# A change to a kernel

A Trainium2 kernel in Tile for eight cores. Each change is traced through the code before it is run; then its result is given, and at the end why.

## The inputs

From the reference program:

~~~python
D_MODEL = 2048
BATCH = 1
SEQ = 256
DEPTH = 1
GRID_W = 64
CTX_LEN = 256
N_MOD = 9
D_FF = 5504
A_HEADS = 8
A_HEAD_DIM = 128
A_DIM = A_HEADS * A_HEAD_DIM
A_CHUNK = 128
ROWS_PER_CHUNK = A_CHUNK // GRID_W
SSD_HEADS = 16
SSD_HEAD_DIM = 64
SSD_DIM = SSD_HEADS * SSD_HEAD_DIM
SSD_GROUPS = 2
SSD_HPG = SSD_HEADS // SSD_GROUPS
SSD_STATE = 128
SSD_CHUNK = 128
CONV_W = 5
XBC_DIM = SSD_DIM + 2 * SSD_GROUPS * SSD_STATE
MIX_DIM = A_DIM + SSD_DIM
IN_COLS = 2 * A_DIM + SSD_DIM + XBC_DIM + 2 * SSD_HEADS
EPS = 1e-6
kernel_name = 'hybrid_gmlp_ssd_macaron_prefix_block'
_first_inputs = setup_float32
_narrow_inputs = setup_float32
~~~

The reference program's inputs, by name, type and shape, before any split over the cores:

~~~text
x: bfloat16 [1, 256, 2048]
c: bfloat16 [1, 2048]
ctx: bfloat16 [1, 256, 2048]
c_ctx: bfloat16 [2048]
w_mod: bfloat16 [1, 2048, 18432]
b_mod: bfloat16 [1, 18432]
norm_ffn1: bfloat16 [1, 2048]
ffn1_w_gate: bfloat16 [1, 2048, 5504]
ffn1_w_up: bfloat16 [1, 2048, 5504]
ffn1_w_down: bfloat16 [1, 5504, 2048]
norm_mix: bfloat16 [1, 2048]
w_in: bfloat16 [1, 2048, 4640]
conv_w: bfloat16 [1, 5, 1536]
conv_b: bfloat16 [1, 1536]
dt_bias: bfloat16 [1, 2, 16]
a_log: bfloat16 [1, 2, 16]
d_skip: bfloat16 [1, 16]
ssd_norm_g: bfloat16 [1, 1024]
gmlp_norm_g: bfloat16 [1, 1024]
gmlp_norm_b: bfloat16 [1, 1024]
gmlp_w_s: bfloat16 [1, 8, 128, 128]
gmlp_b_s: bfloat16 [1, 8, 128]
w_out: bfloat16 [1, 2048, 2048]
norm_ffn2: bfloat16 [1, 2048]
ffn2_w_gate: bfloat16 [1, 2048, 5504]
ffn2_w_up: bfloat16 [1, 2048, 5504]
ffn2_w_down: bfloat16 [1, 5504, 2048]
norm_final: bfloat16 [2048]
~~~

## The kernel

This version passes the check below. Parts that the changes do not touch are left out, as marked.

~~~python
from contextlib import ExitStack
import concourse.bass as bass
import concourse.tile as tile
from concourse import mybir
BF = mybir.dt.bfloat16
U16 = mybir.dt.uint16
F32 = mybir.dt.float32
AF = mybir.ActivationFunctionType
OP = mybir.AluOpType
AX = mybir.AxisListType
ALL = ("core_a", "core_b", "hbm")
EPS = 1e-6
D = 2048
FF = 688
NSEM = 40
def input_shard_spec():
    return {
        "x": (None, None, ALL),
        "ctx": (None, None, ALL),
        "norm_ffn1": (None, ALL),
        "norm_mix": (None, ALL),
        "norm_ffn2": (None, ALL),
# ... lines 23 to 39 left out
def kernel(tc, ins, outs):
    nc = tc.nc
    with (
        tc.sbuf_pool(name="sb", bufs=1) as sb,
        tc.sbuf_pool(name="dn", bufs=1) as dn,
        tc.psum_pool(name="ps", bufs=1) as ps,
    ):
        with tc.manual_schedule(), ExitStack() as stack:
            _body(tc, nc, ins, outs[0], sb, ps, dn, stack)
def _body(tc, nc, ins, out, sb, ps, dn, stack):
    V, S, G, T, Y = nc.vector, nc.scalar, nc.gpsimd, nc.tensor, nc.sync
    def t(shape, dtype, name, **kw):
        return sb.tile(shape, dtype, name=name, **kw)
    doff = [0]
    def td(shape, dtype, name):
        n = 1
        for z in shape[1:]:
            n *= z
        n = (n * (2 if dtype == BF else 4) + 31) // 32 * 32
        o = doff[0]
        doff[0] += n
        assert doff[0] <= 24576, (name, doff[0])
        return dn.tile(shape, dtype, name=name, offset=o)
    def keep_warm(n, src):
        pw = ps.tile([128, 256], F32, name="warm", tag="tr", bufs=2)
        for _ in range(n):
            T.matmul(pw[:], idb[:], src, start=True, stop=True)
    def pmm(shape=(128, 512), dtype=F32, name="mm"):
        return ps.tile(list(shape), dtype, name=name, tag="mm", bufs=4)
    def psm(shape, dtype=F32, name="sm"):
        return ps.tile(list(shape), dtype, name=name, tag="sm", bufs=2)
    def ptr(shape, dtype=BF, name="tr"):
        return ps.tile(list(shape), dtype, name=name, tag="tr", bufs=2)
    SS0 = [t([128, 8, 2], F32, f"SS0{w}") for w in range(2)]
    H = [t([128, 8, 516], BF, f"H{j}") for j in range(2)]
    RS = [[t([128, 8, 256 + 4 * h], BF, f"RS{h}{j}") for j in range(2)] for h in range(2)]
    XG = [[H[j][:, :, 258:514] for j in range(2)], [H[j][:, :, 0:256] for j in range(2)]]
    SSQ = [t([128, 8, 2], F32, f"SSQ{h}") for h in range(2)]
    SH3 = t([128, 8, 4], BF, "SH3")
    SH6 = t([128, 8, 4], BF, "SH6")
    VST = t([128, 8, 4], F32, "VST")
    SSG = t([128, 8, 2], F32, "SSG")
    SSQ2 = t([128, 8, 2], F32, "SSQ2")
    shared = [*SS0, *H, *RS[0], *RS[1], *SSQ, SH3, SH6, VST, SSG, SSQ2]
    A2 = [H[0][:, :, 0:256], H[0][:, :, 258:514], H[1][:, :, 0:256], H[1][:, :, 258:514], RS[0][0][:], RS[0][1][:]]
    AO, SO = RS[0]
    X2G = [RS[1][0][:, :, 0:256], RS[1][1][:, :, 0:256]]
    FIN = RS[1]
    cc = stack.enter_context(tc.collective(replica_groups=[list(range(8))], shared_outs=[z[:] for z in shared], sems=NSEM))
    chain = []
    def dep(a, b):
        tc.add_manual_dep(a.ins, b.ins.name, mybir.DependencyInfo(mybir.DependencyClass.Sync, mybir.DependencyReason.DATA), reason="order")
    def ld(out_, in_, after=None, lag=3):
        i = Y.dma_start(out=out_, in_=in_)
        if len(chain) >= lag:
            dep(i, chain[-lag])
        if after is not None:
            dep(i, after)
        chain.append(i)
        return i
    def ld3(dst, src, n, after=None):
        step = 16 // n
        for k in range(0, 16, step):
            ld(dst[:, k : k + step], src[:, k : k + step], after)
    stA = t([128, 8, 256], BF, "stA", tag="snd", bufs=2)
    stB = t([128, 8, 256], BF, "stB", tag="snd", bufs=2)
    xtok = stA[:, 0:4, :]
    crow = t([32, 128], BF, "crow")
    prow = t([64, 128], BF, "prow")
    V.memset(prow[:], 0.0)
    wrm = t([128, 16], F32, "wrm")
    V.memset(wrm[:], 0.0)
    S.dma_start(out=xtok[:, 0:2, :], in_=ins["x"][0].rearrange("(b p) d -> p b d", p=128))
    pid = Y.partition_id()
    G.dma_start(out=crow[0:16, :], in_=ins["c"][0].rearrange("(k p) -> k p", p=128))
    G.dma_start(out=crow[16:32, :], in_=ins["c_ctx"].rearrange("(k p) -> k p", p=128))
    S.activation(wrm[:], wrm[:], AF.Silu)
    gate1 = t([128, 16, FF], BF, "gate1", tag="gate")
    up1 = t([128, 16, FF], BF, "up1", tag="up")
    gv1 = ins["ffn1_w_gate"][0].rearrange("(kb p) n -> p kb n", p=128)
    alg = t([128, 4], BF, "alg")
    pidg = G.partition_id()
    pidv = V.partition_id()
    bm = ins["b_mod"][0].rearrange("(k n) -> k n", k=9)
    wmv = ins["w_mod"][0].rearrange("(kb p) n -> p kb n", p=128)
    def load_wmod(k, after=None, halves=None):
        if halves is not None:
            for q in range(2):
                ld(halves[q], wmv[:, 8 * q : 8 * q + 8, bass.ds(pid * 256 + k * 2048, 256)], after)
            return halves
        wm = sb.tile([128, 16, 256], BF, name=f"wm{k}", tag="wm", bufs=2)
        ld3(wm, wmv[:, :, bass.ds(pid * 256 + k * 2048, 256)], 2, after)
        return wm
    wm = {}
    wm[1] = load_wmod(1)
    Y.dma_start(out=prow[18:20, :], in_=ins["norm_ffn1"][0].rearrange("(j p) -> j p", p=128))
    Y.dma_start(out=alg[:], in_=ins["a_log"][0].rearrange("a b -> (a b)").partition_broadcast(128))
    uv1 = ins["ffn1_w_up"][0].rearrange("(kb p) n -> p kb n", p=128)
    gv2 = ins["ffn2_w_gate"][0].rearrange("(kb p) n -> p kb n", p=128)
    uv2 = ins["ffn2_w_up"][0].rearrange("(kb p) n -> p kb n", p=128)
    def load_w(wt, src):
        for a, b in ((0, 344), (344, FF)):
            ld3(wt[:, :, a:b], src[:, :, a:b], 2)
    idf = t([128, 128], F32, "idf")
    onf = t([128, 128], F32, "onf")
    LE = t([128, 128], F32, "LE")
    GE = t([128, 128], F32, "GE")
    LT = t([128, 128], F32, "LT")
    GT = t([128, 128], F32, "GT")
# ... lines 149 to 159 left out
    def late_params():
# ... lines 161 to 164 left out
        G.dma_start(out=prw2[8:9, :], in_=ins["gmlp_norm_b"][:, :])
        grp = pidg // 4
        coff = [pidg * 128, grp * 128 + 1024, grp * 128 + 1280]
        for i in range(3):
            G.dma_start(out=prw2[10 + 6 * i : 15 + 6 * i, :], in_=ins["conv_w"][0][:, bass.ds(coff[i], 128)])
            G.dma_start(out=prw2[15 + 6 * i : 16 + 6 * i, :], in_=ins["conv_b"][:, bass.ds(coff[i], 128)])
        for h in range(2):
            G.dma_start(out=dsk[64 * h : 64 * h + 64, :], in_=ins["d_skip"][:, h : h + 1].partition_broadcast(64))
# ... lines 173 to 185 left out
    if True:
        nsem = [0]
        def bcast(dst, src, pattern="R p f -> S p R f", a2a=False):
            sem = cc.sems[nsem[0]]
            nsem[0] += 1
            kw = {"rearrange": pattern} if a2a else {"repeat": pattern}
            inc = cc.remote_dma_broadcast_einops(dst, src, remote_sem=sem, **kw)
            cc.wait_inc(sem, inc, acquire=[dst])
        def rstd_cols(dst, src_sum, n, scale):
            G.tensor_scalar(dst, src_sum, scale, EPS, op0=OP.mult, op1=OP.add)
            G.tensor_tensor(out=dst, in0=dst, in1=mhalf[:, 0:n], op=OP.pow)
        ssq0 = t([128, 4], F32, "ssq0")
        junk = t([128, 256], F32, "junk")
        def stream_stats(w):
            for i in range(2 * w, 2 * w + 2):
                q_ = S.activation(junk[:], xtok[:, i, :], AF.Square, accum_out=ssq0[:, i : i + 1])
            bcast(SS0[w][:], ssq0[:, 2 * w : 2 * w + 2])
            return q_
        def stream_cols(w):
            p_ = ptr([128, 2, 256])
            for j in range(2):
                for i in range(2):
                    T.transpose(p_[:, j, i * 128 : i * 128 + 128], xtok[:, 2 * w + i, j * 128 : j * 128 + 128], idb[:])
            V.tensor_copy(xT[:, :, 256 * w : 256 * w + 256], p_[:])
# ... lines 210 to 224 left out
        def early_columns():
            p_ = ptr([128, 64])
            T.transpose(p_[:], prow[:], idb[0:64, 0:64])
            V.tensor_copy(pcol[:, 0:20], p_[:, 0:20])
        bmc = pcol[:, 0:18].rearrange("p (j k) -> p k j", j=2)
        modc = t([128, 9, 2, 2], F32, "modc")
        def mod_done(k, pm):
            V.tensor_tensor(out=modc[:, k], in0=pm[:], in1=bmc[:, k, :].unsqueeze(2).to_broadcast([128, 2, 2]), op=OP.add)
# ... lines 233 to 246 left out
        def scale_cols(i, k):
            V.tensor_scalar(Ac[:, i], modc[:, k], 1.0, None, op0=OP.add)
            g = pcol[:, 18 + 2 * i : 20 + 2 * i]
            V.tensor_tensor(out=Ac[:, i], in0=Ac[:, i], in1=g.unsqueeze(2).to_broadcast([128, 2, 2]), op=OP.mult)
        rc0 = t([128, 4], F32, "rc0")
        def normalise(w):
            rs0 = t([128, 2], F32, "rs0", bufs=2)
            V.tensor_reduce(out=rs0[:], in_=SS0[w][:].rearrange("p r f -> p f r"), axis=AX.X, op=OP.add)
            rstd_cols(rc0[:, 2 * w : 2 * w + 2], rs0[:], 2, 1.0 / D)
            for i in range(2 * w, 2 * w + 2):
                V.tensor_scalar(xn[:, i, :], xtok[:, i, :], rc0[:, i : i + 1], None, op0=OP.mult)
            p_ = ptr([128, 2, 256])
            for j in range(2):
                for i in range(2):
                    T.transpose(p_[:, j, i * 128 : i * 128 + 128], xn[:, 2 * w + i, j * 128 : j * 128 + 128], idb[:])
            return p_
# ... lines 263 to 272 left out
        hs = [[stB[:, 4 + 2 * w + j, :] for j in range(2)] for w in range(2)]
        def modulate(w, src):
            for j in range(2):
                i = V.tensor_scalar(hs[w][j], src[j], Ac[:, 0, j, w : w + 1], modc[:, 0, j, w : w + 1], op0=OP.mult, op1=OP.add)
                bcast(XG[1 - w][j], hs[w][j])
            return i
# ... lines 279 to 288 left out
        def tail_pack(gt, ut, nm):
            tl = t([128, 16, 112], BF, nm, tag="tailw")
            G.memset(tl[:, :, 48:64], 0.0)
            G.tensor_copy(tl[:, :, 0:48], gt[:, :, 640:688])
            G.tensor_copy(tl[:, :, 64:112], ut[:, :, 640:688])
            return tl
# ... lines 295 to 298 left out
        def act1_of(f):
            return act1[:, f, :] if f < 5 else act1t[:]
        def kblocks():
            return [(j, R) for j in range(2) for R in range(8)]
        HS = [slice(256, 512), slice(0, 256)]
        HW = [1, 0]
        def glu1(h, f, gs, us, n):
            sg = t([128, 256], F32, "sg", tag="k2", bufs=2)
            S.activation(sg[0:n, :], gs, AF.Silu)
            V.tensor_tensor(out=act1_of(f)[0:n, HS[h]], in0=us, in1=sg[0:n, :], op=OP.mult)
        def gu1_pair(h):
            pq4 = [pmm([128, 256]) for _ in range(4)]
            for i, wt in enumerate((gate1, up1)):
                ko = [[(j, R) for R in range(8)] for j in range(2)] if i == 0 else [[(j, R) for R in range(4 * q, 4 * q + 4) for j in range(2)] for q in range(2)]
                for q in range(2):
                    for f in range(2):
                        for n, (j, R) in enumerate(ko[q]):
                            T.matmul(pq4[2 * f + i][:], wt[:, 2 * R + j, f * 128 : f * 128 + 128], XG[h][j][:, R, :], start=q == 0 and n == 0, stop=q == 1 and n == 7)
            for f in range(2):
                glu1(h, f, pq4[2 * f][:], pq4[2 * f + 1][:], 128)
        def gu1_f(h, f, mid=None):
            pg, pu = pmm([128, 256]), pmm([128, 256])
            for wt, pp in ((gate1, pg), (up1, pu)):
                if wt is up1 and mid is not None:
                    mid()
                for n, (j, R) in enumerate(kblocks()):
                    T.matmul(pp[:], wt[:, 2 * R + j, f * 128 : f * 128 + 128], XG[h][j][:, R, :], start=n == 0, stop=n == 15)
            glu1(h, f, pg[:], pu[:], 128)
        def gu1_trio(h, mid):
            pl = [[pmm([128, 256]) for _ in range(3)], None]
            for i, wt in enumerate((gate1, up1)):
                if i:
                    pl[1] = [psm([128, 256]), psm([128, 256]), pmm([128, 256])]
                for q in range(2):
                    for f in range(2, 5):
                        for n, (j, R) in enumerate((j, R) for R in range(4 * q, 4 * q + 4) for j in range(2)):
                            T.matmul(pl[i][f - 2][:], wt[:, 2 * R + j, f * 128 : f * 128 + 128], XG[h][j][:, R, :], start=q == 0 and n == 0, stop=q == 1 and n == 7)
                        if i and q:
# ... lines 337 to 339 left out
        def gu1_tail(h):
            pt = pmm([128, 256])
            for n, (j, R) in enumerate(kblocks()):
                T.matmul(pt[0:112, :], tail1[:, 2 * R + j, :], XG[h][j][:, R, :], start=n == 0, stop=n == 15)
            glu1(h, 5, pt[0:48, :], pt[64:112, :], 48)
# ... lines 345 to 351 left out
        def context_input():
            pcx = normalise(1)
            V.tensor_copy(xnT[:, :, 256:512], pcx[:])
            return modulate(1, [xnT[:, j, 256:512] for j in range(2)])
        mids = []
        gu1_trio(1, lambda: mids.append(context_input()))
# ... lines 358 to 369 left out
        wdt = t([128, 16, 32], BF, "wdt")
        wi = t([128, 5, 16, 128], BF, "wi")
        IXS, IB, IC, IZ, IU = range(5)
        o1, o2, o3 = 2048, 3072, 4608
        ld(wdt[:], wiv[:, :, o3 : o3 + 32])
        ld3(wv[:, :, 0:128], wiv[:, :, bass.ds(pid * 128 + 1024, 128)], 2)
        ld3(wi[:, IB], wiv[:, :, bass.ds(grpy * 128 + (o2 + 1024), 128)], 2)
        gate2 = t([128, 16, FF], BF, "gate2", tag="gate")
        up2 = t([128, 16, FF], BF, "up2", tag="up")
        def later_columns():
            p_ = ptr([128, 64])
            T.transpose(p_[:], prw2[:], idb[0:64, 0:64])
            V.tensor_copy(pcol[:, 20:46], p_[:, 2:28])
            for i in range(3):
                for tap in range(5):
                    G.tensor_scalar(cdg[:, i, tap, :], idf[:], pcol[:, 28 + 6 * i + tap : 29 + 6 * i + tap], None, op0=OP.mult)
            V.tensor_copy(dskf[:], dsk[:])
            V.tensor_scalar(ddg[:], idb[:], dskf[:], None, op0=OP.mult)
            p_ = ptr([128, 128])
            T.transpose(p_[:], wsr[:], idb[:])
            V.tensor_copy(wsT[:], p_[:])
        def spatial_bias():
            pw = psm([128, 128])
            T.matmul(pw[:], onb[:], wsT[:], start=True, stop=True)
            V.scalar_tensor_tensor(T2[:], pw[:], pcol[:, 26:27], bsr[:], op0=OP.mult, op1=OP.add)
        def half_bias():
            for i in range(3):
                V.tensor_scalar(hcb[:, i : i + 1], pcol[:, 33 + 6 * i : 34 + 6 * i], 0.5, None, op0=OP.mult)
        cdg = t([128, 3, 5, 128], BF, "cdg")
        dskf = t([128, 1], F32, "dskf")
        ddg = t([128, 128], BF, "ddg")
        wsT = t([128, 128], BF, "wsT")
        T2 = t([128, 128], F32, "T2")
        hcb = t([128, 3], F32, "hcb")
        G2 = t([128, 2, 2], F32, "G2")
        x1 = [[t([128, 256], F32, f"x1_{h}{j}") for j in range(2)] for h in range(2)]
        sq = [[t([128, 256], BF, f"sq_{h}{j}") for j in range(2)] for h in range(2)]
        def down1(h, j):
            snd = t([128, 8, 256], BF, "snd", bufs=2)
            for s2 in range(4):
                if j == 0 and s2 == 0:
                    pds = [pmm([128, 256]) for _ in range(2)]
                    last = 4 if h == 0 else 5
                    early = [f for f in range(6) if f != last]
                    for f, q in [(f, q) for q in range(2) for f in early] + [(last, 0), (last, 1)]:
                        T.matmul(pds[q][:], d1[:, f, 256 * q : 256 * q + 128], act1_of(f)[:, HS[h]], start=f == 0, stop=f == last)
                    V.tensor_copy(snd[:, 0, :], pds[0][:])
                    S.copy(snd[:, 1, :], pds[1][:])
                    continue
                pd = pmm([128, 2, 256])
                for q in range(2):
                    blk = 2 * (2 * s2 + q) + j
                    for f in range(6):
                        T.matmul(pd[:, q, :], d1[:, f, blk * 128 : blk * 128 + 128], act1_of(f)[:, HS[h]], start=f == 0, stop=f == 5)
                if s2 % 2 == 0:
                    V.tensor_copy(snd[:, 2 * s2 : 2 * s2 + 2, :], pd[:])
                else:
                    S.copy(snd[:, 2 * s2 : 2 * s2 + 2, :], pd[:])
            bcast(RS[h][j][:, :, 0:256], snd[:], "R p S f -> S p R f", a2a=True)
        def resid1(h, j):
            w = HW[h]
            pr = t([128, 256], F32, "rsum", tag="k1", bufs=4)
            V.tensor_reduce(out=pr[:], in_=RS[h][j][:, :, 0:256].rearrange("p r f -> p f r"), axis=AX.X, op=OP.add)
            V.scalar_tensor_tensor(x1[h][j][:], pr[:], G2[:, j, w : w + 1], xT[:, j, HS[h]], op0=OP.mult, op1=OP.add)
            xg = t([128, 256], BF, "xg", bufs=2)
            V.tensor_scalar(xg[:], x1[h][j][:], Ac[:, 1, j, w : w + 1], None, op0=OP.mult)
            bcast(XG[h][j], xg[:])
            S.activation(sq[h][j][:], x1[h][j][:], AF.Square)
        def resid1b(h):
            pq = psm([128, 2])
            for tb in range(2):
                for j in range(2):
                    T.matmul(pq[:, tb : tb + 1], sq[h][j][:, tb * 128 : tb * 128 + 128], onb[:, 0:1], start=j == 0, stop=j == 1)
            sqs = t([128, 2], F32, "sqs", bufs=2)
            i = V.tensor_copy(sqs[:], pq[:])
            bcast(SSQ[h][:], sqs[:])
            return i
        gu1_pair(0)
        down1(1, 0)
        down1(1, 1)
        mod_cols(2)
        wm[3] = load_wmod(3)
        mod_cols(4)
        ld3(wi[:, IC], wiv[:, :, bass.ds(grpy * 128 + (o2 + 1280), 128)], 2)
        ld3(wi[:, IXS], wiv[:, :, bass.ds(pid * 128 + o2, 128)], 2)
        wm[5] = load_wmod(5)
        ld3(wi[:, IU], wiv[:, :, bass.ds(pid * 128, 128)], 2)
        ld3(wi[:, IZ], wiv[:, :, bass.ds(pid * 128 + o1, 128)], 2)
        later_columns()
        half_bias()
# ... lines 460 to 465 left out
        for d_ in range(2):
            V.tensor_copy(wv[:, :, 128 + 2 * d_ : 130 + 2 * d_], wdt[:, :, bass.ds(pidv * 2 + 16 * d_, 2)])
        wm[7] = load_wmod(7, halves=[RS[1][q][:, :, 0:256] for q in range(2)])
        def shift3():
            mod_cols(3)
            s3 = t([128, 4], BF, "s3")
            V.tensor_copy(s3[:], modc[:, 3].rearrange("p j w -> p (j w)"))
            bcast(SH3[:], s3[:])
        gu1_f(0, 3, shift3)
        def row_diag(rc, n, nm):
            dg = t([128, n, 128], F32, "dg" + nm, tag="k2" if n > 2 else "k1", bufs=2 if n > 2 else 4)
            for i in range(n):
                V.tensor_scalar(dg[:, i, :], idf[:], rc[:, i : i + 1], None, op0=OP.mult)
            return dg
        def row_bcast(dg, n, outs_):
            pb_ = psm([128, n, 128])
            for i in range(n):
                T.matmul(pb_[:, i, :], onf[:], dg[:, i, :], start=True, stop=True)
            for o, sc in outs_:
                if sc is None:
                    S.copy(o, pb_[:].rearrange("p a b -> p (a b)"))
                else:
                    S.activation(o, pb_[:].rearrange("p a b -> p (a b)"), AF.Copy, scale=sc)
        def sum_cores(src, n, nm):
            o = t([128, n], F32, nm)
            V.tensor_reduce(out=o[:], in_=src.rearrange("p r f -> p f r"), axis=AX.X, op=OP.add)
            return o
        rcol = [None, None]
        rball = t([128, 512], F32, "rball")
        def mixstats(h):
            sm_ = sum_cores(SSQ[h][:], 2, f"ssum{h}")
            rcol[h] = t([128, 2], F32, f"rcol{h}")
            rstd_cols(rcol[h][:], sm_[:], 2, 1.0 / D)
        def mixrow(h, dg):
            row_bcast(dg, 2, [(rball[:, 256 * HW[h] : 256 * HW[h] + 256], None)])
        resid1b(1)
        gu1_tail(0)
        gu1_f(0, 4)
        mixstats(1)
        dgm1 = row_diag(rcol[1], 2, "m1")
        load_w(gate2, gv2)
        down1(0, 0)
        mixrow(1, dgm1)
        bwi = t([128, 5, 2], F32, "bwi")
        def shift_cols(i):
            pb = psm([128, 2])
            for n, (j, R) in enumerate(kblocks()):
                T.matmul(pb[:], wi[:, i, 2 * R + j, :], SH3[:, R, 2 * j : 2 * j + 2], start=n == 0, stop=n == 15)
            V.tensor_copy(bwi[:, i, :], pb[:])
        for j in range(2):
            V.tensor_copy(H[j][:, :, 256:258], SH3[:, :, 2 * j : 2 * j + 2])
        shift_cols(IB)
        bv = t([128, 132], F32, "bv")
        bdc = t([128, 4], F32, "bdc")
        pb = psm([128, 4])
        for n, (j, R) in enumerate(kblocks()):
            T.matmul(pb[:], SH3[:, R, 2 * j + 1 : 2 * j + 2].to_broadcast([128, 128]), wv[:, 2 * R + j, 128:132], start=n == 0, stop=n == 15)
        V.tensor_tensor(out=bdc[:], in0=pb[:], in1=dtb[:], op=OP.add)
        pb = psm([128, 132])
        for n, (j, R) in enumerate(kblocks()):
            T.matmul(pb[:], SH3[:, R, 2 * j : 2 * j + 1].to_broadcast([128, 128]), wv[:, 2 * R + j, :], start=n == 0, stop=n == 15)
        V.tensor_copy(bv[:], pb[:])
        V.tensor_tensor(out=bv[:, 128:132], in0=bv[:, 128:132], in1=dtb[:], op=OP.add)
        shift_cols(IXS)
        hbz = t([128, 1], F32, "hbz")
        down1(0, 1)
        resid1(0, 0)
        def proj(i):
            pp = ps.tile([128, 257], F32, name="pz", tag="tr", bufs=2) if i == IZ else pmm([128, 257])
            for n, (j, R) in enumerate(kblocks()):
                T.matmul(pp[:], wi[:, i, 2 * R + j, :], H[j][:, R, 0:257], start=n == 0, stop=n == 15)
            if i == IZ:
                V.tensor_scalar(hbz[:], pp[:, 256:257], 0.5, None, op0=OP.mult)
            else:
                V.tensor_copy(bwi[:, i, 0:1], pp[:, 256:257])
            return pp
        def proj2(i, mid=None):
            pp = pmm([128, 512])
            for n, (j, R) in enumerate(kblocks()):
                if n == 8 and mid is not None:
                    mid()
                T.matmul(pp[:].rearrange("p (w n) -> p w n", w=2), wi[:, i, 2 * R + j, :], H[j][:, R, :].rearrange("p (w n) -> p w n", w=2)[:, :, 0:256], start=n == 0, stop=n == 15)
            return pp
        def pad(pp, i):
            tmp = t([128, 256], F32, "ctmp", bufs=2)
            V.tensor_tensor(out=tmp[:], in0=pp[:, 0:256], in1=rball[:, 0:256], op=OP.mult)
            pt_ = t([128, 2, 260], BF, "cpad", bufs=2)
            G.memset(pt_[:, 0, 0:2], 0.0)
            G.memset(pt_[:, 0, 258:260], 0.0)
            V.tensor_scalar(pt_[:, 0, 2:258], tmp[:], bwi[:, i, 0:1], None, op0=OP.add)
            return pt_
        def pad2(pp, i):
            tmp = t([128, 512], F32, "ctmp2", tag="k2", bufs=2)
            V.tensor_tensor(out=tmp[:], in0=pp[:], in1=rball[:], op=OP.mult)
            pt_ = t([128, 2, 260], BF, "cpad", bufs=2)
            G.memset(pt_[:, :, 0:2], 0.0)
            G.memset(pt_[:, :, 258:260], 0.0)
            if i == IXS:
                S.activation(pt_[:, 0, 2:258], tmp[:, 0:256], AF.Identity, bias=bwi[:, i, 0:1])
            else:
                V.tensor_scalar(pt_[:, 0, 2:258], tmp[:, 0:256], bwi[:, i, 0:1], None, op0=OP.add)
            V.tensor_scalar(pt_[:, 1, 2:258], tmp[:, 256:512], bwi[:, i, 1:2], None, op0=OP.add)
            return pt_
        def silu_tanh(dst, src, hbias):
            th = t([128, 256], F32, "th", bufs=2)
            hf = t([128, 256], F32, "hf", tag="k1", bufs=4)
            S.activation(th[:], src, AF.Tanh, bias=hbias, scale=0.5)
            S.activation(hf[:], src, AF.Identity, bias=hbias, scale=0.5)
            V.scalar_tensor_tensor(dst, th[:], 1.0, hf[:], op0=OP.add, op1=OP.mult)
        def conv(pt_, i):
            pc = pmm([128, 256])
            for tap in range(5):
                T.matmul(pc[:], cdg[:, i, tap, :], pt_[:, 0, tap : tap + 256], start=tap == 0, stop=tap == 4)
            o = td([128, 256], BF, f"cv{i}")
            silu_tanh(o[:], pc[:], hcb[:, i : i + 1])
            return o
        def conv2(pt_, i):
            pc = pmm([128, 512])
            for tap in range(5):
                T.matmul(pc[:].rearrange("p (w n) -> p w n", w=2), cdg[:, i, tap, :], pt_[:, :, tap : tap + 256], start=tap == 0, stop=tap == 4)
            return pc
        def silu2(pc, i):
            o = td([128, 512], BF, f"cv{i}")
            for w in range(2):
                ws = slice(256 * w, 256 * w + 256)
                S.activation(o[:, ws], pc[:, ws], AF.Silu, bias=pcol[:, 33 + 6 * i : 34 + 6 * i])
            return o
        def tokmajor(src):
            p__ = ptr([128, 4, 128])
            for tb in range(4):
                T.transpose(p__[:, tb, :], src[:, tb * 128 : tb * 128 + 128], idb[:])
            return p__
        def softplus_a(raw, h):
            dts = t([128, 2, 4], F32, f"dts{h}")
            S.activation(dts[:], raw[:], AF.Softplus)
            a = t([128, 2, 4], F32, f"aa{h}")
            V.tensor_tensor(out=a[:], in0=dts[:], in1=negA[:].unsqueeze(1).to_broadcast([128, 2, 4]), op=OP.mult)
            return dts, a
        rawx = t([128, 2, 4], F32, "rawx")
        gvt = td([128, 2, 128], F32, "gvt")
        vst = t([128, 4], F32, "vst")
        pv = []
        for tb in range(2):
            pp = pmm([128, 132])
            for n, (j, R) in enumerate(kblocks()):
                T.matmul(pp[:], XG[1][j][:, R, tb * 128 : tb * 128 + 128], wv[:, 2 * R + j, :], start=n == 0, stop=n == 15)
            pv.append(t([128, 132], F32, "pv", bufs=2))
            V.scalar_tensor_tensor(pv[tb][:], pp[:], rcol[1][:, tb : tb + 1], bv[:], op0=OP.mult, op1=OP.add)
            V.tensor_copy(rawx[:, tb, :], pv[tb][:, 128:132])
        dtx, ax = softplus_a(rawx, 1)
        resid1(0, 1)
        pC = proj(IC)
        ptC = pad(pC, IC)
        E = [td([128, 4, 128], BF, f"E{c}") for c in range(2)]
        EA = [td([128, 4, 128], BF, f"EA{c}") for c in range(2)]
        pe = psm([128, 5, 4])
        T.matmul(pe[:, 0:2, 0:2], LE[:], ax[:, :, 0:2], start=True, stop=True)
        T.matmul(pe[:, 0:2, 2:4], GE[:], ax[:, :, 2:4], start=True, stop=True)
        T.matmul(pe[:, 2:4, :], onf[:], ax[:], start=True, stop=True)
        T.matmul(pe[:, 4, 0:2], GT[:], ax[:, 0, 0:2], start=True, stop=True)
        T.matmul(pe[:, 4, 2:4], LT[:], ax[:, 1, 2:4], start=True, stop=True)
        pacs = []
        for c in range(2):
            pac = pmm([128, 4, 128])
            pacs.append(pac)
            for i in range(4):
                T.matmul(pac[:, i, :], ax[:, c, i : i + 1].to_broadcast([128, 128]), (LE if i < 2 else GE)[:], start=True, stop=True)
        acol = t([128, 2, 4], F32, "acol")
        V.tensor_copy(acol[:], pe[:, 0:2, :])
        dwx = t([128, 3, 4], F32, "dwx")
        S.activation(dwx[:], pe[:, 2:5, :], AF.Exp)
        dx, wx = dwx[:, 0:2, :], dwx[:, 2, :]
        for c in range(2):
            sg_ = t([128, 4, 128], F32, "seg", tag="k2", bufs=2)
            for i in range(4):
                V.tensor_scalar(sg_[:, i, :], pacs[c][:, i, :], acol[:, c, i : i + 1], 0.0, op0=OP.subtract, op1=OP.min)
            S.activation(EA[c][:], pacs[c][:], AF.Exp)
            S.activation(E[c][:], sg_[:], AF.Exp)
        def mask_decays():
            for c in range(2):
                for i in range(4):
                    V.scalar_tensor_tensor(E[c][:, i, :], E[c][:, i, :], dtx[:, c, i : i + 1], (LE if i < 2 else GE)[:], op0=OP.mult, op1=OP.mult)
        for d_ in range(2):
            V.tensor_tensor(out=wx[:, 2 * d_ : 2 * d_ + 2], in0=wx[:, 2 * d_ : 2 * d_ + 2], in1=dtx[:, d_, 2 * d_ : 2 * d_ + 2], op=OP.mult)
        pu = proj(IU)
        sqc = resid1b(0)
        wo = t([128, 16, 256], BF, "wo", tag="wm", bufs=2)
        ld3(wo, ins["w_out"][0].rearrange("(kb p) n -> p kb n", p=128), 2, sqc)
        h6 = [t([128, 8, 256], BF, "h6", tag="snd", bufs=2) for _ in range(2)]
        wm[6] = load_wmod(6, halves=[z[:] for z in h6])
        load_w(up2, uv2)
        cx = conv(ptC, IC)
        mixstats(0)
        for tb in range(2):
            S.activation(gvt[:, tb, :], pv[tb][:, 0:128], AF.Gelu, accum_out=vst[:, 2 * tb : 2 * tb + 1])
            S.activation(junk[:, 0:128], gvt[:, tb, :], AF.Square, accum_out=vst[:, 2 * tb + 1 : 2 * tb + 2])
        bcast(VST[:], vst[:])
        pz = proj(IZ)
        ut = t([128, 256], F32, "ut", tag="k1", bufs=4)
        V.tensor_tensor(out=ut[:], in0=pu[:, 0:256], in1=rball[:, 0:256], op=OP.mult)
        gu = td([128, 256], F32, "gu")
        S.activation(gu[:], ut[:], AF.Gelu, bias=bwi[:, IU, 0:1])
        zt = t([128, 256], F32, "zt", tag="k1", bufs=4)
        V.tensor_tensor(out=zt[:], in0=pz[:, 0:256], in1=rball[:, 0:256], op=OP.mult)
        dgm0 = row_diag(rcol[0], 2, "m0")
        zs = td([128, 256], F32, "zs")
        raw = t([128, 2, 4], F32, "rawc")
        for tb in range(2):
            pp = psm([128, 4])
            for n, (j, R) in enumerate(kblocks()):
                T.matmul(pp[:], XG[0][j][:, R, tb * 128 : tb * 128 + 128], wv[:, 2 * R + j, 128:132], start=n == 0, stop=n == 15)
            V.scalar_tensor_tensor(raw[:, tb, :], pp[:], rcol[0][:, tb : tb + 1], bdc[:], op0=OP.mult, op1=OP.add)
        silu_tanh(zs[:], zt[:], hbz[:])
        zsg = td([128, 256], F32, "zsg")
        EC = [td([128, 4, 128], BF, f"EC{c}") for c in range(2)]
# ... lines 681 to 683 left out
        we = t([128, 2, 4], F32, "wec")
        pX = proj2(IXS, lambda: mixrow(0, dgm0))
        V.tensor_scalar(zsg[:], zs[:], pcol[:, 24:25], None, op0=OP.mult)
        vs = sum_cores(VST[:], 4, "vsum")
        mu = t([128, 2], F32, "mu")
        var = t([128, 2], F32, "var")
# ... lines 690 to 692 left out
        V.tensor_tensor(out=m2[:], in0=mu[:], in1=mu[:], op=OP.mult)
# ... lines 694 to 699 left out
        for tb in range(2):
            V.tensor_scalar(vn[:, tb, :], gvt[:, tb, :], mu[:, tb : tb + 1], rv[:, tb : tb + 1], op0=OP.subtract, op1=OP.mult)
        ptX = pad2(pX, IXS)
        we2 = [t([128, 2, 4], F32, f"we2{c}") for c in range(2)]
        def ctx_decays():
            pe = psm([128, 2, 4])
            for tb in range(2):
                T.matmul(pe[:, tb, 0:2], GT[:], ac[:, tb, 0:2], start=True, stop=tb == 1)
                if tb == 0:
                    T.matmul(pe[:, tb, 0:2], onf[:], ac[:, 1, 0:2], start=False, stop=True)
                T.matmul(pe[:, tb, 2:4], LT[:], ac[:, tb, 2:4], start=True, stop=tb == 0)
                if tb == 1:
                    T.matmul(pe[:, tb, 2:4], onf[:], ac[:, 0, 2:4], start=False, stop=True)
            S.activation(we[:], pe[:], AF.Exp)
            S.activation(wrm[:, 1:2], wrm[:, 0:1], AF.Silu)
        pB = proj2(IB, ctx_decays)
        pcX = conv2(ptX, IXS)
        cvX = silu2(pcX, IXS)
        ptB = pad2(pB, IB)
        pm_ = pmm([128, 256])
        for tb in range(2):
            T.matmul(pm_[:, tb * 128 : tb * 128 + 128], vn[:, tb, :], wsT[:], start=True, stop=True)
        pcB = conv2(ptB, IB)
        cvB = silu2(pcB, IB)
        V.tensor_tensor(out=we[:], in0=we[:], in1=dtc[:], op=OP.mult)
        for c in range(2):
            own, far = slice(2 * c, 2 * c + 2), slice(2 - 2 * c, 4 - 2 * c)
            V.tensor_copy(we2[c][:, :, own], we[:, :, own])
            V.tensor_tensor(out=we2[c][:, :, far], in0=we[:, :, far], in1=dx[:, 1 - c, far].unsqueeze(1).to_broadcast([128, 2, 2]), op=OP.mult)
        sT = t([128, 256], F32, "sT", tag="k1", bufs=4)
        for tb in range(2):
            V.scalar_tensor_tensor(sT[:, tb * 128 : tb * 128 + 128], pm_[:, tb * 128 : tb * 128 + 128], pcol[:, 25:26], T2[:], op0=OP.mult, op1=OP.add)
        ao = t([128, 256], BF, "ao")
        V.tensor_tensor(out=ao[:], in0=sT[:], in1=gu[:], op=OP.mult)
        bcast(AO[:], ao[:])
        pxt = tokmajor(cvX)
        xtk = td([128, 2, 128], BF, "xtk")
# ... lines 737 to 756 left out
        M = E
        pPs = []
        def b_products():
            pbt = tokmajor(cvB)
            S.copy(btk[:], pbt[:])
            for c in range(2):
                tk = slice(c * 128, c * 128 + 128)
                pPs.append(psm([128, 128]))
                T.matmul(pPs[c][:], cvB[:, tk], cx[:, tk], start=True, stop=True)
        pm7 = mod_cols(7, new=pmm, late=True, between=b_products)
        for c in range(2):
            pP = pPs[c]
            if c:
                pP = t([128, 128], F32, "pPs", tag="k1", bufs=4)
                S.copy(pP[:], pPs[c][:])
            (G if c else V).tensor_tensor(out=E[c][:], in0=E[c][:], in1=pP[:].unsqueeze(1).to_broadcast([128, 4, 128]), op=OP.mult)
        mod_done(7, pm7)
        scale_cols(2, 7)
        x1A = [td([128, 256], F32, f"x1A{j}") for j in range(2)]
        SP = [td([128, 4, 64], BF, f"SP{c}") for c in range(2)]
        for c in range(2):
            far = slice(2 - 2 * c, 4 - 2 * c)
            pS = pmm([128, 4, 64])
            for tb in range(2):
                T.matmul(pS[:].rearrange("p a b -> p (a b)"), btk[:, 2 + tb, :], xw[c][:, tb].rearrange("p a b -> p (a b)"), start=tb == 0, stop=tb == 1)
                if tb == 0:
                    T.matmul(pS[:, far, :].rearrange("p a b -> p (a b)"), btk[:, 1 - c, :], xwx[:, far, :].rearrange("p a b -> p (a b)"), start=False, stop=False)
            S.copy(SP[c][:], pS[:])
        yT = [pmm([128, 128], name=f"yT{c}") for c in range(2)]
        def y_skip(c):
            for hh in range(2):
                T.matmul(yT[c][64 * hh : 64 * hh + 64, :], ddg[:, 64 * hh : 64 * hh + 64], cvX[:, c * 128 : c * 128 + 128], start=True, stop=False)
        def y_local(c, last):
            for hh in range(2):
                for d_ in range(2):
                    T.matmul(yT[c][64 * hh : 64 * hh + 64, :], xtk[:, c, 64 * hh : 64 * hh + 64], M[c][:, 2 * d_ + hh, :], start=False, stop=last and d_ == 1)
        def y_state(c, last):
            for hh in range(2):
                for d_ in range(2):
                    T.matmul(yT[c][64 * hh : 64 * hh + 64, :], SP[c][:, 2 * d_ + hh, :], EC[c][:, 2 * d_ + hh, :], start=False, stop=last and d_ == 1)
        y_skip(0)
        y_skip(1)
        y_local(0, False)
        y_state(0, True)
        y_state(1, False)
        y_local(1, True)
        yo = t([128, 256], BF, "yo")
        for c in range(2):
            tk = slice(c * 128, c * 128 + 128)
            V.tensor_tensor(out=yo[:, tk], in0=yT[c][:], in1=zsg[:, tk], op=OP.mult)
        bcast(SO[:], yo[:])
        yz = td([128, 256], F32, "yz")
        for c in range(2):
            tk = slice(c * 128, c * 128 + 128)
            V.tensor_tensor(out=yz[:, tk], in0=yT[c][:], in1=zs[:, tk], op=OP.mult)
        ysq = t([128, 256], BF, "ysq")
        S.activation(ysq[:], yz[:], AF.Square)
        pa = [pmm([128, 256], name=f"pa{j}") for j in range(2)]
        def attn_out(j):
            for R in range(8):
                T.matmul(pa[j][:], wo[:, R, j * 128 : j * 128 + 128], AO[:, R, :], start=R == 0, stop=False)
        attn_out(0)
        def state_sums():
            pq = psm([128, 2])
            for tb in range(2):
                T.matmul(pq[:, tb : tb + 1], ysq[:, tb * 128 : tb * 128 + 128], onb[:, 0:1], start=True, stop=True)
            sqs = t([128, 2], F32, "sqs", bufs=2)
            V.tensor_copy(sqs[:], pq[:])
            bcast(SSG[:], sqs[:])
        for j in range(2):
            V.tensor_scalar(x1A[j][:], x1[1][j][:], Ac[:, 2, j, 0:1], None, op0=OP.mult)
        mod_cols(6, between=state_sums)
        s6 = t([128, 4], BF, "s6")
        V.tensor_copy(s6[:], modc[:, 6].rearrange("p j w -> p (j w)"))
        bcast(SH6[:], s6[:])
        h8 = [t([128, 8, 256], BF, "h8", tag="snd", bufs=2) for _ in range(2)]
        wm[8] = load_wmod(8, halves=[z[:] for z in h8])
        rg = t([128, 4], F32, "rg")
        for g in range(2):
            V.tensor_reduce(out=rg[:].rearrange("p (b g) -> p g b", g=2)[:, g, :], in_=SSG[:, 4 * g : 4 * g + 4, :].rearrange("p r f -> p f r"), axis=AX.X, op=OP.add)
        rgc = t([128, 4], F32, "rgc")
        rstd_cols(rgc[:], rg[:], 4, 1.0 / 512)
        x2 = [t([128, 256], F32, f"x2_{j}") for j in range(2)]
        sq2 = [t([128, 256], BF, f"sq2_{j}") for j in range(2)]
        x2t = t([128, 2, 256], F32, "x2t")
        u = [t([128, 256], BF, f"u{tb}", tag="k2", bufs=2) for tb in range(2)]
        attn_out(1)
        pp2 = [[pmm([128, 256]) for _ in range(2)], [psm([128, 256]) for _ in range(2)]]
        for tb in range(2):
            for g in range(2):
                for R in range(4):
                    T.matmul(pp2[tb][g][:], SO[:, 4 * g + R, tb * 128 : tb * 128 + 128], wo[:, 8 + 4 * g + R, :], start=R == 0, stop=R == 3)
        for j in range(2):
            V.tensor_copy(RS[1][j][:, :, 256:257], SH6[:, :, 2 * j : 2 * j + 1])
        for tb in range(2):
            e = t([128, 256], F32, "e0", tag="k1", bufs=4)
            for cs in (slice(0, 256),) if tb == 0 else (slice(0, 128), slice(128, 256)):
                S.activation(e[:, cs], pp2[tb][0][:, cs], AF.Copy, scale=rgc[:, 2 * tb : 2 * tb + 1])
                V.scalar_tensor_tensor(u[tb][:, cs], pp2[tb][1][:, cs], rgc[:, 2 * tb + 1 : 2 * tb + 2], e[:, cs], op0=OP.mult, op1=OP.add)
        mod_cols(5, new=pmm)
        m5A = t([128, 2], F32, "m5A")
        V.tensor_tensor(out=m5A[:], in0=modc[:, 5, :, 0], in1=Ac[:, 2, :, 0], op=OP.mult)
        for j in range(2):
# ... lines 860 to 862 left out
            xgi = V.scalar_tensor_tensor(xg[:], pa[j][:], m5A[:, j : j + 1], x1A[j][:], op0=OP.mult, op1=OP.add)
            bcast(X2G[j], xg[:])
        for j in range(2):
            V.scalar_tensor_tensor(x2[j][:], pa[j][:], modc[:, 5, j, 0:1], x1[1][j][:], op0=OP.mult, op1=OP.add)
            S.activation(sq2[j][:], x2[j][:], AF.Square)
        keep_warm(6, xT[:, 0, 0:256])
        mod_cols(8)
        m8c = t([128, 2], F32, "m8c")
        V.tensor_scalar(m8c[:], modc[:, 8, :, 0], 0.5, None, op0=OP.mult)
        for j in range(2):
            p__ = ps.tile([128, 2, 128], F32, name="trf", tag="tr", bufs=2)
# ... lines 874 to 877 left out
        for tb in range(2):
            for j in range(2):
                T.matmul(pq[:, tb : tb + 1], sq2[j][:, tb * 128 : tb * 128 + 128], onb[:, 0:1], start=j == 0, stop=j == 1)
        sqs = t([128, 2], F32, "sqs", bufs=2)
        sq2c = V.tensor_copy(sqs[:], pq[:])
        bcast(SSQ2[:], sqs[:])
        tail2 = tail_pack(gate2, up2, "tail2")
        S.activation(wrm[:, 1:2], wrm[:, 0:1], AF.Silu)
        doff[0] = 0
        d2 = td([128, 6, 8, 256], BF, "d2")
        dv2 = ins["ffn2_w_down"][0]
        for R in range(8):
# ... lines 890 to 893 left out
        def glu2(f, gq, uq, n_):
            V.tensor_copy(bgu[0:n_, f, 0:1], gq[:, 256:257])
            V.tensor_copy(bgu[0:n_, f, 1:2], uq[:, 256:257])
            gs, us = gq[:, 0:256], uq[:, 0:256]
            tg = t([128, 256], F32, "tg", tag="k1", bufs=4)
            tu = t([128, 256], F32, "tu", tag="k1", bufs=4)
            V.tensor_tensor(out=tg[0:n_, :], in0=gs, in1=rb2[0:n_, :], op=OP.mult)
            S.activation(tg[0:n_, :], tg[0:n_, :], AF.Silu, bias=bgu[0:n_, f, 0:1])
            V.tensor_tensor(out=tu[0:n_, :], in0=us, in1=rb2[0:n_, :], op=OP.mult)
            a_ = act2[0:n_, f, :] if f < 5 else act2t[0:n_, :]
            V.scalar_tensor_tensor(a_, tu[0:n_, :], bgu[0:n_, f, 1:2], tg[0:n_, :], op0=OP.add, op1=OP.mult)
            bcast(A2[f] if f < 5 else A2[f][0:48, :, 0:256], a_)
        pq4 = [pmm([128, 257]) for _ in range(4)]
        for j in range(2):
            for f in range(2):
                for i, wt in enumerate((gate2, up2)):
                    for R in range(8):
                        T.matmul(pq4[2 * f + i][:], wt[:, 2 * R + j, f * 128 : f * 128 + 128], RS[1][j][:, R, 0:257], start=j == 0 and R == 0, stop=j == 1 and R == 7)
            if j == 0:
                sm_ = sum_cores(SSQ2[:], 2, "ssum2")
                rc2 = t([128, 2], F32, "rc2")
                rstd_cols(rc2[:], sm_[:], 2, 1.0 / D)
# ... lines 916 to 923 left out
        for n, (j, R) in enumerate(kblocks()):
# ... lines 925 to 942 left out
        def fin_stats(tb):
            ss = t([128, 1], F32, "ssf", bufs=2)
            V.tensor_reduce(out=ss[:], in_=FIN[tb][:, :, 256 : 258 + 2 * tb].bitcast(F32), axis=AX.XY, op=OP.add)
            S.activation(ss[:], ss[:], AF.Sqrt, scale=1.0 / D, bias=epsc[:])
            V.reciprocal(rfin[:, tb : tb + 1], ss[:])
        def fin_out(tb, a, b, eng):
            if eng is V:
                V.tensor_scalar(ots[tb][:, a:b, :], FIN[tb][:, a:b, 0:256], rfin[:, tb : tb + 1], None, op0=OP.mult)
            else:
                S.activation(ots[tb][:, a:b, :], FIN[tb][:, a:b, 0:256], AF.Copy, scale=rfin[:, tb : tb + 1])
            q_ = S if eng is S and tb else Y
            q_.dma_start(out=out[0, tb * 128 : tb * 128 + 128, a * 256 : b * 256], in_=ots[tb][:, a:b, :].rearrange("p r f -> p (r f)"))
# ... lines 955 to 975 left out
~~~

## The check

Each version is built for the chip and then run in the instruction-level simulator with its race detector on. The run must end, and the outputs must be finite and agree with the reference within bounds. A version can fail by a data race, a semaphore race, a deadlock, NaN or inf, wrong values, a read of memory that it has not written, or a refusal by the build. The simulator fills memory that was never written with NaN and refuses most reads of bytes that still belong to an earlier tile. Tile gives a tile its slot at its first write; tiles of one tag take their slots in the order in which the code first writes them, while other ready work may be reordered; a deadlock over slots is found when the kernel is built.

## Change 1, to the kernel above

~~~diff
--- before.py
+++ after.py
@@ -77,12 +77,14 @@
     SSQ = [t([128, 8, 2], F32, f"SSQ{h}") for h in range(2)]
     SH3 = t([128, 8, 4], BF, "SH3")
     SH6 = t([128, 8, 4], BF, "SH6")
+    CG = t([128, 8, 64], BF, "CG")
     VST = t([128, 8, 4], F32, "VST")
     SSG = t([128, 8, 2], F32, "SSG")
     SSQ2 = t([128, 8, 2], F32, "SSQ2")
-    shared = [*SS0, *H, *RS[0], *RS[1], *SSQ, SH3, SH6, VST, SSG, SSQ2]
+    shared = [*SS0, *H, *RS[0], *RS[1], *SSQ, SH3, SH6, CG, VST, SSG, SSQ2]
     A2 = [H[0][:, :, 0:256], H[0][:, :, 258:514], H[1][:, :, 0:256], H[1][:, :, 258:514], RS[0][0][:], RS[0][1][:]]
     AO, SO = RS[0]
+    BG = RS[0][1][:, :, 0:128]
     X2G = [RS[1][0][:, :, 0:256], RS[1][1][:, :, 0:256]]
     FIN = RS[1]
     cc = stack.enter_context(tc.collective(replica_groups=[list(range(8))], shared_outs=[z[:] for z in shared], sems=NSEM))
@@ -120,6 +122,8 @@
     alg = t([128, 4], BF, "alg")
     pidg = G.partition_id()
     pidv = V.partition_id()
+    pidt = T.partition_id()
+    quart = pidt % 4
     bm = ins["b_mod"][0].rearrange("(k n) -> k n", k=9)
     wmv = ins["w_mod"][0].rearrange("(kb p) n -> p kb n", p=128)
     def load_wmod(k, after=None, halves=None):
@@ -403,7 +407,7 @@
         hcb = t([128, 3], F32, "hcb")
         G2 = t([128, 2, 2], F32, "G2")
         x1 = [[t([128, 256], F32, f"x1_{h}{j}") for j in range(2)] for h in range(2)]
-        sq = [[t([128, 256], BF, f"sq_{h}{j}") for j in range(2)] for h in range(2)]
+        sq = [[None, None], [None, None]]
         def down1(h, j):
             snd = t([128, 8, 256], BF, "snd", bufs=2)
             for s2 in range(4):
@@ -434,6 +438,7 @@
             xg = t([128, 256], BF, "xg", bufs=2)
             V.tensor_scalar(xg[:], x1[h][j][:], Ac[:, 1, j, w : w + 1], None, op0=OP.mult)
             bcast(XG[h][j], xg[:])
+            sq[h][j] = t([128, 256], BF, f"sq_{h}{j}", tag=f"sq{j}")
             S.activation(sq[h][j][:], x1[h][j][:], AF.Square)
         def resid1b(h):
             pq = psm([128, 2])
@@ -515,6 +520,7 @@
         for j in range(2):
             V.tensor_copy(H[j][:, :, 256:258], SH3[:, :, 2 * j : 2 * j + 2])
         shift_cols(IB)
+        shift_cols(IC)
         bv = t([128, 132], F32, "bv")
         bdc = t([128, 4], F32, "bdc")
         pb = psm([128, 4])
@@ -546,9 +552,18 @@
                     mid()
                 T.matmul(pp[:].rearrange("p (w n) -> p w n", w=2), wi[:, i, 2 * R + j, :], H[j][:, R, :].rearrange("p (w n) -> p w n", w=2)[:, :, 0:256], start=n == 0, stop=n == 15)
             return pp
-        def pad(pp, i):
+        def group_slice(i, n, off, dst):
+            pp = ps.tile([128, n], F32, name="grp", tag="tr", bufs=2)
+            for m, (j, R) in enumerate(kblocks()):
+                T.matmul(pp[:], wi[:, i, 2 * R + j, :], H[j][:, R, bass.ds(off, n)], start=m == 0, stop=m == 15)
+            o = t([128, n], BF, f"grp{i}")
+            S.copy(o[:], pp[:])
+            bcast(dst, o[:])
+        def grouped(src):
+            return src[:, bass.ds((pidv // 4) * 4, 4), :]
+        def pad(src, i):
             tmp = t([128, 256], F32, "ctmp", bufs=2)
-            V.tensor_tensor(out=tmp[:], in0=pp[:, 0:256], in1=rball[:, 0:256], op=OP.mult)
+            V.tensor_tensor(out=tmp[:].rearrange("p (q n) -> p q n", q=4), in0=grouped(src), in1=rball[:, 0:256].rearrange("p (q n) -> p q n", q=4), op=OP.mult)
             pt_ = t([128, 2, 260], BF, "cpad", bufs=2)
             G.memset(pt_[:, 0, 0:2], 0.0)
             G.memset(pt_[:, 0, 258:260], 0.0)
@@ -556,7 +571,10 @@
             return pt_
         def pad2(pp, i):
             tmp = t([128, 512], F32, "ctmp2", tag="k2", bufs=2)
-            V.tensor_tensor(out=tmp[:], in0=pp[:], in1=rball[:], op=OP.mult)
+            if i == IB:
+                V.tensor_tensor(out=tmp[:].rearrange("p (q n) -> p q n", q=4), in0=grouped(pp), in1=rball[:].rearrange("p (q n) -> p q n", q=4), op=OP.mult)
+            else:
+                V.tensor_tensor(out=tmp[:], in0=pp[:], in1=rball[:], op=OP.mult)
             pt_ = t([128, 2, 260], BF, "cpad", bufs=2)
             G.memset(pt_[:, :, 0:2], 0.0)
             G.memset(pt_[:, :, 258:260], 0.0)
@@ -613,9 +631,8 @@
             V.scalar_tensor_tensor(pv[tb][:], pp[:], rcol[1][:, tb : tb + 1], bv[:], op0=OP.mult, op1=OP.add)
             V.tensor_copy(rawx[:, tb, :], pv[tb][:, 128:132])
         dtx, ax = softplus_a(rawx, 1)
+        group_slice(IC, 64, quart * 64, CG[:])
         resid1(0, 1)
-        pC = proj(IC)
-        ptC = pad(pC, IC)
         E = [td([128, 4, 128], BF, f"E{c}") for c in range(2)]
         EA = [td([128, 4, 128], BF, f"EA{c}") for c in range(2)]
         pe = psm([128, 5, 4])
@@ -648,6 +665,8 @@
         for d_ in range(2):
             V.tensor_tensor(out=wx[:, 2 * d_ : 2 * d_ + 2], in0=wx[:, 2 * d_ : 2 * d_ + 2], in1=dtx[:, d_, 2 * d_ : 2 * d_ + 2], op=OP.mult)
         pu = proj(IU)
+        group_slice(IB, 128, quart * 128 + (quart // 2) * 2, BG)
+        ptC = pad(CG[:], IC)
         sqc = resid1b(0)
         wo = t([128, 16, 256], BF, "wo", tag="wm", bufs=2)
         ld3(wo, ins["w_out"][0].rearrange("(kb p) n -> p kb n", p=128), 2, sqc)
@@ -712,10 +731,10 @@
                     T.matmul(pe[:, tb, 2:4], onf[:], ac[:, 0, 2:4], start=False, stop=True)
             S.activation(we[:], pe[:], AF.Exp)
             S.activation(wrm[:, 1:2], wrm[:, 0:1], AF.Silu)
-        pB = proj2(IB, ctx_decays)
+        ctx_decays()
         pcX = conv2(ptX, IXS)
         cvX = silu2(pcX, IXS)
-        ptB = pad2(pB, IB)
+        ptB = pad2(BG, IB)
         pm_ = pmm([128, 256])
         for tb in range(2):
             T.matmul(pm_[:, tb * 128 : tb * 128 + 128], vn[:, tb, :], wsT[:], start=True, stop=True)
@@ -837,7 +856,7 @@
         rgc = t([128, 4], F32, "rgc")
         rstd_cols(rgc[:], rg[:], 4, 1.0 / 512)
         x2 = [t([128, 256], F32, f"x2_{j}") for j in range(2)]
-        sq2 = [t([128, 256], BF, f"sq2_{j}") for j in range(2)]
+        sq2 = [t([128, 256], BF, f"sq2_{j}", tag=f"sq{j}") for j in range(2)]
         x2t = t([128, 2, 256], F32, "x2t")
         u = [t([128, 256], BF, f"u{tb}", tag="k2", bufs=2) for tb in range(2)]
         attn_out(1)
~~~

### Trace

1. The hunks, in order.
 - `CG` [128,8,64] BF joins `shared`. `BG` aliases `RS[0][1][:, :, 0:128]`, whose storage is also `SO`.
 - `pidt` and `quart` are registers on the tensor engine.
 - The four `sq` tiles move to tags `sq0`/`sq1` and are created in `resid1`.
 - `shift_cols(IC)` is added: one `sm` PSUM tile, writing `bwi[:, IC, :]`.
 - `group_slice` is new: a `tr` PSUM tile, tile `grp{i}`, one broadcast and one semaphore. `grouped` is new, and `pad` takes a gathered source.
 - `pad2` reads `grouped(pp)` when `i == IB`.
 - `proj(IC)` and `proj2(IB, ...)` go. `group_slice` is called for IC and IB, and `ctx_decays()` is called directly.
 - `sq2` shares the `sq` tags.

2. Space. `CG` adds 8·64·2 = 1024 bytes per partition, `grp2` 128 and `grp1` 256: 1408 in all. `sq` and `sq2` were six tiles of 512 bytes and become two slots, saving 2048. The net is 640 bytes less.

3. Semaphores. The printed `bcast` calls give 2 (SS0), 4 (modulate), 4 (down1), 4 (resid1), 2 (resid1b), then SH3, VST, AO, SO, SSG, SH6, two X2G, SSQ2 and six A2: 31. The FIN sends are in omitted lines. Two new ones make 33 before FIN, leaving 7 of `NSEM = 40`. Nothing printed exceeds the limit.

4. Slots of `sq0`/`sq1`. Could h=0 overwrite h=1 before it is read? `resid1b(1)` is written before `resid1(0, 0)`, and its matmuls read `sq[1][j]`. `resid1b(0)` reads `sq[0][j]` long before `sq2` is first written. The creation inside `resid1` comes before its use, so the `None` entries are replaced, provided the omitted lines hold the h=1 calls before `resid1b(1)`. Tile releases each slot in that order.

5. Indices of `group_slice`. For IC the offset is quart·64 = 0, 64, 128, 192, within H columns 0:256. For IB it is quart·128 + (quart//2)·2 = 0, 128, 258, 386. The last run ends at 514 of 516, and columns 256:258 are skipped. Sixteen matmuls accumulate into one [128,128] F32 tile, 512 bytes in one bank, with `start` on m=0 only. The SBUF moving operand and the ScalarE evacuation `S.copy(o[:], pp[:])` are legal.

6. Is the regrouping right? `grouped` takes R = 0..3 on cores 0–3 and R = 4..7 on cores 4–7. For C, four runs of 64 form 256 columns; for B, four runs of 128 form 512. The views of `rball` with `q=4` match both. The weights are loaded by `grpy`, whose definition is omitted, but the load pattern is unchanged.

7. Biases. `proj(IC)` used to write `bwi[:, IC, 0:1]` from column 256. Now `shift_cols(IC)` writes it, after `ld3(wi[:, IC], ...)`. `shift_cols(IB)` still fills both columns for IB. `ctx_decays` keeps its position in the text; `we` is written before its product with `dtc`. No reader is left without a writer.

8. Slots and waits. The `tr` tiles of `group_slice` are each released by `S.copy`, and `pz` follows. Removing two `mm` tiles lowers that pressure. `pad(CG[:], IC)` on the vector engine waits for all cores' C slices; those depend on tensor, scalar and send work traced earlier, so no cycle appears.

9. First remote reuse of `RS[0][1]`: can a peer's B slice land while this core is still reducing `RS[0][1]` in `resid1(0, 1)`? A sender with quart 0 or 1 reads only columns 0:256, which do not need XG[0]. However, `bass.ds(off, n)` is a register offset whose range over quart reaches 386..513, so a dependency covering the range waits on `XG[0][1]` from every core. Each core sends that after its `tensor_reduce` of `RS[0][1]`. This reuse closes by data, given that range tracking.

10. Second remote reuse: `BG` is read by `V.tensor_tensor(... in0=grouped(pp) ...)` in `pad2(BG, IB)`, and later `bcast(SO[:], yo[:])` writes all of `RS[0][1]` on every core, columns 0:128 included. Take core A fast and core B slow, with what follows about B's progress.
 - A's `yo` needs M, SP, EC, `cvX`, `cx` and `zsg`. These rest on XG, SSQ, VST, CG and BG.
 - The last thing A needs from B for `yo` is B's BG slice. B sends that right after `group_slice(IB, ...)`, well before B's own `pad2`.

11. Does any later message from B hold A back? After `pad2`, B sends `AO`, from `ao`, later on its vector queue. A reads `AO` first in `attn_out(0)`, which is written after `bcast(SO[:], yo[:])`. `yo` has no `AO` operand. `mod_cols(7, ...)` is partly omitted; it is a weight product with `b_products` between, and nothing shown makes it take a peer's message. So B's read before A's write has no message chain.

12. Does the receiving side close it? `bcast` passes `acquire=[dst]` to `cc.wait_inc`, ordering B's later reads after arrival. B's own tile dependencies order B's own accesses, not A's send. A ready signal per destination, or a wait for AO on the sending engine, would order it, but no printed line shows either. The Trainium skill's big-picture page says the engines synchronise only through semaphores, and warns that unsynchronised access to one memory is a hazard.

13. Other reuses for comparison. `AO` over `RS[0][0]` follows VST from all cores, sent after their `resid1(0, 0)`. X2G over `RS[1]` follows SO from all cores, sent after `mod_cols(7, ...)`. A2 over H and `RS[0]` follows X2G from all cores. Each is closed by data; SO over `BG` is the one that is not. Before the change, SO over `RS[0][1]` was closed by `XG[0][1]`; the new reader came after that message.

14. Weighing. Space, indices, slots and biases close. The remaining fault is A's remote SO write against B's read of `BG` in `pad2`, unordered on the printed lines. A detector that follows ordering rather than timing would report it even when the values come out right. The doubt is whether the collective adds its own handshake for a destination. The forecast is a data race on `RS[0][1]`.

Verdict before the run: it fails with a data race (chance of passing: 42 in 100).

### Result

The version failed with a data race.

~~~text
concourse.bass_interp.WorkerRaceCondition: Worker process crashed during simulation: 1 (exit code 1), 2 (exit code 1), 3 (exit code 1), 4 (exit code 1), 6 (exit code 1), 7 (exit code 1), 8 (exit code 1)
Worker 1 raised bass_rust.RaceCondition: Multi-core race on RS01_110: prior op issued by core 0, current op issued by core 3 (detected on core 0)
WRITE(RS01_110) without proper synchronization with prior op READ(RS01_110) which is core 0 DVE instruction #139, but this WRITE is only synchronized with core 0 DVE instructions through #111.
Prior Instruction I-1729 : DVE TensorTensor wait:S[DMAHOSTGEN2_88]>=80 out=[dt.float32@ctmp2_1728_set:[[512, 128], [1, 512]]] in=[dt.bfloat16@RS01_110_set:R[DVE_tmp_4748][[2048, 128], [256, 4], [1, 128]], dt.float32@rball_1062_set:[[512, 128], [1, 512]]] op=AluOpType.mult  update:S[DVE_88]++1 layer=timed_kernel
Current Instruction I-1866 :  PL RemoteDMABroadcastHostgenTriggerAnt wait:S[DVE_88]>=160 out=[dt.bfloat16@RS01_110_set:[[2048, 128], [1, 2048]]] in=[dt.bfloat16@yo_1863_set:[[256, 128], [1, 256]]] contiguous_bytes=512 remote_sem=122 remote_sem_name=collective_21_88 local_sem_update=SyncUpdate(sync_type='semaphore', id=163, ant_name='DMAHOSTGEN2_88', update_mode='sem-add-imm', update_value=16, update_reg=None) src_stride_d=0 src_stride_i=262144 src_stride_j=0 dst_stride_s=512 dst_stride_i=262144 dst_stride_j=0 dim_i=128 dim_j=1 dst_shared=False cce=0 cce_dtype=0 replica_group_size=8 port_peer_o [cut]
Prior Instruction Traceback:
File "kernel.py", line 48, in kernel
_body(tc, nc, ins, outs[0], sb, ps, dn, stack)
File "kernel.py", line 737, in _body
ptB = pad2(BG, IB)
File "kernel.py", line 575, in pad2
V.tensor_tensor(out=tmp[:].rearrange("p (q n) -> p q n", q=4), in0=grouped(pp), in1=rball[:].rearrange("p (q n) -> p q n", q=4), op=OP.mult)
~~~

## Trying a fix

Steps 10 to 12 found it: core 3's I-1866, the `SO` send, overwrites `RS01_110` after core 0's `pad2` read, DVE #139, but is ordered only through #111. The send must follow every core's `AO`, whose `ao` comes later on DVE than that read.

~~~diff
--- before.py
+++ after.py
@@ -819,4 +819,9 @@
         y_state(0, True)
         y_state(1, False)
+        pa = [pmm([128, 256], name=f"pa{j}") for j in range(2)]
+        def attn_out(j):
+            for R in range(8):
+                T.matmul(pa[j][:], wo[:, R, j * 128 : j * 128 + 128], AO[:, R, :], start=R == 0, stop=False)
+        attn_out(0)
         y_local(1, True)
         yo = t([128, 256], BF, "yo")
@@ -831,9 +836,4 @@
         ysq = t([128, 256], BF, "ysq")
         S.activation(ysq[:], yz[:], AF.Square)
-        pa = [pmm([128, 256], name=f"pa{j}") for j in range(2)]
-        def attn_out(j):
-            for R in range(8):
-                T.matmul(pa[j][:], wo[:, R, j * 128 : j * 128 + 128], AO[:, R, :], start=R == 0, stop=False)
-        attn_out(0)
         def state_sums():
             pq = psm([128, 2])
~~~

`attn_out(0)` waits for all eight `AO` slices before `y_local(1, True)`; `yo` needs that last product, so the `SO` send inherits each core's `pad2` read. `AO` needs nothing from `SO`, so no cycle forms. First writes of `mm` stay yT0, yT1, pa0, pa1, and space and semaphore counts stay put. The remaining risks are a hidden second race, likely on the first reuse of `RS[0][1]`, and values behind the regrouping; both look smaller than the closed fault. Chance of passing: 82 in 100.

The patched version passed the check.

The run confirms that the patched version passes; it was not run on a chip. The patch cures the fault: `SO` now inherits every core's `pad2` read, at the price that `y_local(1, True)` waits for `wo` and all eight `AO` slices. The cause's "must follow every core's `AO`" is too strong: any message that every core sends after its `pad2` read, and that each core awaits before its `SO` send, would do. No printed line needs a second mend.

## Why change 1 failed

The rule, from the checker's message and the settled fact that `acquire=` orders only the receiver's own accesses: a peer's push needs a message sent after the local read. In the kernel before the change, the last readers of `RS[0][1]` ahead of SO were the reductions in `resid1(0, 1)`, and the later `XG[0][1]` message protected them.

On a chip the same pair is unordered: a core late by the span from `pad2` to `yo` would read SO bytes as B. That is possible harm, not only the checker's objection; not run, and timing may usually hide it.

The trace in hindsight. The forecast was right, by the real cause. Steps 10 to 12 decided it.

Step 10 is loose in "These rest on XG, SSQ, VST, CG and BG": VST feeds `mu`, `vn` and `ao`, none an operand of `yo`; it comes before `yo` by the order of the VectorE and TensorE queues. Step 10 is false in "The last thing A needs from B for `yo` is B's BG slice": `resid1b(0)`, written after `group_slice(IB, ...)`, sends B's `SSQ[0]` slice, which `yo` needs through `mixstats(0)` and `mixrow(0, dgm0)`. That slice too leaves before B's `pad2`, which itself reads `rball`, so the conclusion stands.

The recounts hold: 1408 bytes added, 2048 saved, 640 net; 33 semaphores before FIN; offsets 0, 128, 258, 386. SO is the broadcast with index 21, as `collective_21_88` says.

The result settles step 14's doubt about a handshake: none orders this pair. Step 9 leaned on assumed range tracking, and steps 11 and 13 partly on omitted lines; the message bears out step 11, and the patched version reports no race at the reuses of steps 9 and 13.

To carry over. When a buffer that peers push into gains a later local reader, find a message each core sends after that read and check that every peer's next push into those bytes waits for it, directly or through a chain of other waits.
